# A change to a kernel

A Trainium2 kernel in raw Bass. Each change is traced through the code before it is run; then its result is given, and at the end why.

## The inputs

From the reference program:

~~~python
D_MODEL = 1024
BATCH = 1
SEQ = 1024
DEPTH = 1
CHUNK = 64
PLE_DIM = 256
EPS = 1e-6
LRU_WIDTH = D_MODEL // 2
LRU_BLOCKS = 8
LRU_BLOCK = LRU_WIDTH // LRU_BLOCKS
CONV_WIDTH = 4
LRU_C = 8.0
N_Q_HEADS = 8
N_KV_HEADS = 2
HEAD_DIM = 64
Q_GROUP = N_Q_HEADS // N_KV_HEADS
WINDOW = 128
WINDOW_CHUNKS = WINDOW // CHUNK
ATTN_WIDTH = N_Q_HEADS * HEAD_DIM
KV_WIDTH = N_KV_HEADS * HEAD_DIM
MIX_WIDTH = LRU_WIDTH + ATTN_WIDTH
IN_WIDTH = 2 * LRU_WIDTH + ATTN_WIDTH + 2 * KV_WIDTH
D_FF = 4 * D_MODEL
NEG_INF = -1e30
kernel_name = "hymba_rglru_swa_sink_alibi_block"
_drawn_inputs = setup_inputs
def setup_inputs(seed: int = 0) -> dict:
    key = jax.random.key(seed)
    ks = jax.random.split(key, 24)
    f32 = jnp.float32
    def nrm(k, shape, scale):
        return jax.random.normal(k, shape, f32) * scale
    def gain(k, shape):
        return 1.0 + 0.05 * jax.random.normal(k, shape, f32)
    a0 = jax.random.uniform(ks[10], (DEPTH, LRU_WIDTH), f32, 0.9, 0.999)
    base = a0 ** (1.0 / LRU_C)
    lam = jnp.log(base) - jnp.log1p(-base)
    return {
        "x": nrm(ks[0], (BATCH, SEQ, D_MODEL), 1.0),
        "p": nrm(ks[1], (DEPTH, BATCH, SEQ, PLE_DIM), 1.0),
        "g_mix": gain(ks[2], (DEPTH, D_MODEL)),
        "w_in": nrm(ks[3], (DEPTH, D_MODEL, IN_WIDTH), D_MODEL ** -0.5),
        "w_conv": nrm(ks[4], (DEPTH, CONV_WIDTH, LRU_WIDTH), CONV_WIDTH ** -0.5),
        "b_conv": nrm(ks[5], (DEPTH, LRU_WIDTH), 0.02),
        "w_lru_a": nrm(ks[6], (DEPTH, LRU_BLOCKS, LRU_BLOCK, LRU_BLOCK), LRU_BLOCK ** -0.5),
        "b_lru_a": nrm(ks[7], (DEPTH, LRU_WIDTH), 0.02),
        "w_lru_i": nrm(ks[8], (DEPTH, LRU_BLOCKS, LRU_BLOCK, LRU_BLOCK), LRU_BLOCK ** -0.5),
        "b_lru_i": nrm(ks[9], (DEPTH, LRU_WIDTH), 0.02),
        "lru_lambda": lam,
        "sinks": nrm(ks[11], (DEPTH, N_Q_HEADS), 0.5),
        "g_lru_out": gain(ks[12], (DEPTH, LRU_WIDTH)),
        "g_attn_out": gain(ks[13], (DEPTH, ATTN_WIDTH)),
        "w_out": nrm(ks[14], (DEPTH, MIX_WIDTH, D_MODEL), MIX_WIDTH ** -0.5),
        "g_ffn": gain(ks[15], (DEPTH, D_MODEL)),
        "w_ff1": nrm(ks[16], (DEPTH, D_MODEL, D_FF), D_MODEL ** -0.5),
        "w_ff2": nrm(ks[17], (DEPTH, D_FF, D_MODEL), D_FF ** -0.5),
        "g_ple": gain(ks[18], (DEPTH, D_MODEL)),
        "w_ple_gate": nrm(ks[19], (DEPTH, D_MODEL, D_MODEL), D_MODEL ** -0.5),
        "w_ple_proj": nrm(ks[20], (DEPTH, PLE_DIM, D_MODEL), PLE_DIM ** -0.5),
        "g_final": gain(ks[21], (D_MODEL,)),
    }
def setup_inputs(seed=0):
    import zlib
    import numpy as np
    out = dict(_drawn_inputs(seed))
    spreads = {}
    factors = {'b_lru_a': 21.369, 'b_lru_i': 8.0, 'g_ple': 25.929}
    for name, (base, spread) in spreads.items():
        noise = np.random.default_rng([zlib.crc32(name.encode()), seed]).standard_normal(out[name].shape)
        drawn = base * np.exp(spread * noise) if base else spread * noise
        out[name] = __import__('jax').numpy.asarray(drawn.astype(out[name].dtype))
    for name, factor in factors.items():
        out[name] = (out[name] * factor).astype(out[name].dtype)
    return out
~~~

## The kernel

This version passes the check below. Parts that the changes do not touch are left out, as marked.

~~~python
from contextlib import ExitStack
import numpy as np
import concourse.bass as bass
from concourse import mybir
F32 = mybir.dt.float32
F32R = mybir.dt.float32r
ALU = mybir.AluOpType
ACT = mybir.ActivationFunctionType
AX = mybir.AxisListType
P = 128
SEQ = 1024
D = 1024
KD = D // P
HALF = SEQ // 2
LRU = D // 2
LT = LRU // P
ATT = D // 2
HD = 64
# ... lines 19 to 27 left out
PAD = CHUNK
PIECE = 2048
HP = PIECE // 2
# ... lines 31 to 35 left out
FF_BLOCKS = FF // FF_BLOCK
# ... lines 37 to 39 left out
FF_FIRST = IN_PIECES + OUT_PIECES
GATE_FIRST = FF_FIRST + 2
# ... lines 42 to 50 left out
FIRST_FF = ((1, 2, 0, 3), (4, 5, 1, 2))
GATE_AT = [7, 10, 13, 16]
H_MIX, H_LRU, H_ATT, H_PLE = 0, 16, 24, 32
SS_MIX, SS_LRU, SS_ATT, SS_FFN, SS_PLE, SS_FIN = 0, 2, 4, 6, 8, 10
SQ_TILES = [8, 8, 4, 4, 4, 4, 8, 8, 8, 8] + [12, 4, 4]
SQ_BY = [sum(SQ_TILES[:n + 1]) for n in range(len(SQ_TILES))]
RING = 2
# ... lines 58 to 67 left out
SPLIT_SUMS = (SS_MIX, SS_MIX + 1, SS_ATT, SS_ATT + 1, SS_FFN, SS_PLE, SS_PLE + 1)
PRODUCTS = 7
PLAIN = 2
# ... lines 71 to 82 stand in the diff
                  ("lru_lambda", LT), ("g_lru_out", LT), ("g_attn_out", LT), ("g_ffn", KD), ("g_ple", KD),
                  ("g_final", KD), ("sinks", 8)):
    VEC[_name] = slice(sum(v.stop - v.start for v in VEC.values()), sum(v.stop - v.start for v in VEC.values()) + _n)
NVEC = sum(v.stop - v.start for v in VEC.values())
def build(nc, x, p, vectors, gates_w, w_in, w_out, w_ff1, w_ff2, w_ple_gate, w_ple_proj, alibi, out):
    ctx = ExitStack()
    with ctx:
        KB = 1024
        base = -(-(nc.sbuf_base) // 32) * 32
        def at(name, offset, shape, dt=F32):
            return nc.alloc_sbuf_tensor_at(name, shape, dt, offset=base + offset)
        def sem(name):
            return ctx.enter_context(nc.semaphore(name))
        XT, HH, HL, WH, WL, ST = 0, 32 * KB, 64 * KB, 96 * KB, 112 * KB, 128 * KB
        T, Y, G, Q = 144 * KB, 160 * KB, 176 * KB, 192 * KB
        KV = 208 * KB
        xT = at("xT", XT, [P, KD, SEQ])
        h_hi = at("h_hi", HH, [P, KD, SEQ], F32R)
        h_lo = at("h_lo", HL, [P, KD, SEQ], F32R)
# ... lines 102 to 129 left out
        slot_lo = [at(f"slot_lo{i}", o + 2 * KB, [P, LT, P], F32R)[:, :, :] for i, o in enumerate(slot_at)]
# ... lines 131 to 133 left out
        w2_set = at("w2_set", WH, [P, 2, D])
        late_set = (at("late_set0", T, [P, 2, D]), at("late_set1", T + 8 * KB, [P, 2, D]), at("late_set2", G, [P, 2, D]))
        ring_at = (WL + 8 * KB, WL, WH + 8 * KB, WH, Y, Y + 8 * KB, Q, Q + 8 * KB)
        left_hi = [at(f"left_hi{i}", o, [P, HALF], F32R) for i, o in enumerate(ring_at)]
        left_lo = [at(f"left_lo{i}", o + 2 * KB, [P, HALF], F32R) for i, o in enumerate(ring_at)]
        left_raw = [at(f"left_raw{i}", o + 2 * KB, [P, HALF]) for i, o in enumerate(ring_at)]
# ... lines 140 to 145 stand in the diff
                3: h_lo[:, 0:LT, 0:HALF], 4: at("t4_lo", Q, [P, LT, HALF], F32R)}
        t_raw = {1: raw[0][0], 2: raw[1][0], 3: at("t3_raw", Y, [P, LT, HALF]), 4: raw[1][1]}
        late = at("late", KV, [P, 2, HALF])
        sq3 = at("sq3", KV, [P, RING, HALF])
        pT = at("pT", T + 8 * KB, [P, 2, SEQ])
        pT_hi = at("pT_hi", T, [P, 2, SEQ], F32R)
        pT_lo = at("pT_lo", T + 8 * KB, [P, 2, SEQ], F32R)
# ... lines 153 to 159 left out
        acc2 = at("acc2", KV + 4 * (PAD + SEQ), [P, SEQ])
# ... lines 161 to 182 left out
        bank = [ctx.enter_context(nc.psum_tensor(f"bank{i}", [P, HALF], F32)) for i in range(8)]
# ... lines 184 to 199 left out
        w_high, h_high, sq_done, rms_done, lam_exp, gates_sig, lru_tanh, lru_exp, lru_root = (
            sem(n) for n in ("w_high", "h_high", "sq_done", "rms_done", "lam_exp", "gates_sig", "lru_tanh",
                             "lru_exp", "lru_root"))
        gelu_done, vt_read, exp_done, pt0_read, pp_high, gate_sig, x_scaled = (
            sem(n) for n in ("gelu_done", "vt_read", "exp_done", "pt0_read", "pp_high", "gate_sig", "x_scaled"))
        dve_chain, lam_abs, lam_ready, h_ready, main_free, conv_done, lru_m2, state_done = (
            sem(n) for n in ("dve_chain", "lam_abs", "lam_ready", "h_ready", "main_free", "conv_done", "lru_m2",
                             "state_done"))
        y_done, y_normed, s_read, max_done, den_done, pt1_read, o_read, pads_ready = (
            sem(n) for n in ("y_done", "y_normed", "s_read", "max_done", "den_done", "pt1_read", "o_read",
                             "pads_ready"))
        att_normed, ffn_scaled, ffn_high, ffn_ready = (
            sem(n) for n in ("att_normed", "ffn_scaled", "ffn_high", "ffn_ready"))
        w1_in = (sem("w1_in0"), sem("w1_in1"))
        w1_high, w1_split, s_made, prod_done = (sem(n) for n in ("w1_high", "w1_split", "s_made", "prod_done"))
        w2_in, w2_made, w2_spilled = (sem(n) for n in ("w2_in", "w2_made", "w2_spilled"))
        late_in, late_made = sem("late_in"), sem("late_made")
        p1_read, p5_read, u2_made, c22_made, c12_made, c21_made = (
            sem(n) for n in ("p1_read", "p5_read", "u2_made", "c22_made", "c12_made", "c21_made"))
# ... lines 219 to 226 stand in the diff
        fin_diagonal, fin_spread, fin_kept = (sem(n) for n in ("fin_diagonal", "fin_spread", "fin_kept"))
        y_added, pp_ready, gate_scaled, x_gated, fin_ready = (
            sem(n) for n in ("y_added", "pp_ready", "gate_scaled", "x_gated", "fin_ready"))
        def half(hf):
            return slice(hf * HALF, (hf + 1) * HALF)
# ... lines 232 to 234 left out
            return (w1_quarter(raw, 0), s2_raw, s1_raw, w1_quarter(raw, 1), s4_raw, w1_quarter(raw, 2),
                    w1_quarter(raw, 3))[i]
        def at_block(b, each, more):
# ... lines 238 to 248 stand in the diff
            return w[:, k, m * HALF:(m + 1) * HALF]
# ... lines 250 to 256 stand in the diff
        def total_parts(n):
            tok = span(n)[0]
            if n < SS_LRU:
                return acc[:, tok], mix_total_hi[:, tok], total_lo[:, tok]
            if n < SS_PLE:
                return acc[:, tok], (att_total_hi if n < SS_FFN else ffn_total_hi)[:, tok], total_lo[:, tok]
            return acc2[:, tok], mix_total_hi[:, tok], total2_lo[:, tok]
        def total_rest(eng, n):
            src, hi, lo = total_parts(n)
            eng.wait_ge(total_high, SPLIT_SUMS.index(n) + 1)
            eng.tensor_tensor(lo, src, hi, ALU.subtract).then_inc(total_low, 1)
# ... lines 268 to 336 left out
        def add_square(eng, n, i, ring, total):
            q = SQ_BY[n] - SQ_TILES[n] + i
            if n >= 2 and i == 0:
                eng.wait_ge(ss_done, n - 1)
            eng.wait_ge(sq_done, q + 1)
            if q >= 1:
                eng.wait_ge(sq_used, q)
            dst, src = total[:, span(n)[0]], ring_tile(ring, q)
            if i == 0:
                eng.tensor_copy(dst, src).then_inc(sq_used, 1)
            else:
                eng.tensor_tensor(dst, dst, src, ALU.add).then_inc(sq_used, 1)
        u_b22 = nc.dram_tensor("u_b22", (FF_BLOCKS // 2, 2, P, 2, HALF), F32).ap()
        u_t12 = nc.dram_tensor("u_t12", (FF_BLOCKS // 2, 2, P, 2, HALF), F32).ap()
        u_b21 = nc.dram_tensor("u_b21", (FF_BLOCKS // 2, 2, P, 2, HALF), F32).ap()
# ... lines 352 to 355 left out
        def _(sp):
# ... lines 357 to 395 left out
            def load_w2(src):
                for h in (1, 0):
                    sp.dma_start(w2_set[:, h, :], src[h]).then_inc(w2_in, 16)
# ... lines 399 to 410 left out
            def spill_w2(b, dst):
                sp.wait_ge(w2_made, at_block(b, 4, -8))
                sp.dma_start(dst, w2_set[:, :, :]).then_inc(w2_spilled, 16)
# ... lines 414 to 441 stand in the diff
            load_w1(w1_pairs[1, 0], 0)
            spill_b11((0, 0, 1), u_b11[0, 0])
            spill_t12((0, 0, 1), u_t12[0, 0])
            spill_b21((0, 0, 1), u_b21[0, 0])
            spill_b22((1, 0, 1), u_b22[0, 1])
# ... lines 447 to 493 left out
            spill_t12((15, 0, 1), u_t12[7, 1])
# ... lines 495 to 497 left out
            load_step(5)
            spill_b21((15, 0, 1), u_b21[7, 1])
            load_step(6)
# ... lines 501 to 521 stand in the diff
                    i = (s - 64) // 4
                    load_half(2 * GATE_FIRST + i, w_ple_gate[i // 2, i % 2])
            for i in range(2, GATE_PIECES):
                load_piece(GATE_FIRST + i, w_ple_gate, i)
            out_tiles = out.rearrange("(k p) t -> p k t", p=P)
            for part in range(LAST):
                for pair in range(KD // 2):
                    k = 2 * pair
                    sp.wait_ge(out_ready[k], part + 1)
                    sp.wait_ge(out_ready[k + 1], part + 1)
                    sp.dma_start(out_tiles[:, k:k + 2, tokens(part)], result(slice(k, k + 2), part)
                                 ).then_inc(out_done[pair], 16)
# ... lines 534 to 541 left out
        def _(pool):
# ... lines 543 to 548 left out
            def low(s):
                n, h = place(s)
                pool.wait_ge(w_high, s + 1)
                o = h * HP
                lo, hi = w_lo[:, slot(n), o:o + HP], w_hi[:, slot(n), o:o + HP]
                pool.tensor_tensor(lo, stage[:, s % STAGES, :], hi, ALU.subtract).then_inc(w_split, 1)
# ... lines 555 to 583 left out
            def w1_prepare(b, e, use):
                raw = w1_raw[e]
                a11, a21, a12, a22 = (w1_quarter(raw, q) for q in range(4))
                def low(i):
                    pool.wait_ge(w1_high, at_block(b, PRODUCTS, i + 1 - 2 * PRODUCTS))
                    pool.tensor_tensor(slot_lo[i], w1_left(raw, i), slot_hi[i], ALU.subtract).then_inc(w1_split, 1)
# ... lines 590 to 598 left out
                pool.tensor_tensor(s2_raw, s1_raw, a11, ALU.subtract).then_inc(s_made, 1)
                pool.wait_ge(s_made, at_block(b, 4, -5))
                pool.tensor_tensor(s4_raw, a12, s2_raw, ALU.subtract).then_inc(s_made, 1)
# ... lines 602 to 605 left out
            low(2 * FF_FIRST + 3)
# ... lines 607 to 610 left out
            w1_prepare((15, 0, 1), 1, 32 * 7)
            for s in range(STEPS):
                o = ring_slot(s)
# ... lines 614 to 630 stand in the diff
                m, t, tok, _ = cell(q)
                if m == 0:
                    pool.wait_ge(ss_done, SS_PLE + t + 1)
                pool.wait_ge(sq_done, SQ_BY[SS_FIN - 1] + q + 1)
                pool.wait_ge(sq_used, SQ_BY[SS_FIN - 1] + q)
                dst = acc2[:, tok]
                if m == 0:
                    pool.tensor_copy(dst, cell_square(q)).then_inc(sq_used, 1)
                else:
                    pool.tensor_tensor(dst, dst, cell_square(q), ALU.add).then_inc(sq_used, 1)
# ... lines 641 to 649 left out
        def _(pe):
# ... lines 651 to 654 left out
            def group(g, n, kt, m, hf, k_h, h_first, ready, middle=None):
                cols = PIECE // kt
                o, before = main_bank(g)
# ... lines 658 to 660 left out
                for k in range(kt):
# ... lines 662 to 672 left out
                    last = passes(o, sl[0], sl[1], hh, hl, k == 0, k == kt - 1)
                last.then_inc(main_done, 1)
            def first_half():
# ... lines 676 to 688 left out
                for s in range(4):
# ... lines 690 to 692 left out
                    for k in range(4 * h + (s == 0), 4 * h + 4):
# ... lines 694 to 697 left out
                        for m in range(2):
                            c = k * 256 + m * P
                            last = passes(bank[2 * n + m][:, :], w_hi[:, n, c:c + P], w_lo[:, n, c:c + P],
# ... lines 701 to 703 left out
            def sum_rows(n, total, b):
                if n >= 1:
                    pe.wait_ge(rms_done, n)
                tok, width = span(n)
                if n in SPLIT_SUMS:
                    _, hi, lo = total_parts(n)
                    pe.wait_ge(ones_ready, 1)
                    pe.wait_ge(total_low, SPLIT_SUMS.index(n) + 1)
                    pe.matmul(bank[b][:, 0:width], ones_r[:, :], hi, start=True, stop=False)
                    pe.matmul(bank[b][:, 0:width], ones_r[:, :], lo, start=False, stop=True).then_inc(ss_done, 1)
                else:
                    pe.wait_ge(sq_used, SQ_BY[n])
                    pe.matmul(bank[b][:, 0:width], ones[:, :], total[:, tok], start=True, stop=True
                              ).then_inc(ss_done, 1)
            def gates(j):
                pe.wait_ge(gatew_in, 16)
                pe.wait_ge(conv_done, j + 1)
                for hf in range(2):
# ... lines 722 to 726 left out
                    for i in range(2):
                        for n in range(2):
                            block = gate_block(0, n)
                            last = pe.matmul(bank[4 + 2 * hf + i][gate_block(i, n), :], gate_w[block, i, j, block],
                                             yl(j)[block, half(hf)], start=True, stop=True)
                        last.then_inc(gates_done, 1)
            def turn_v(i):
# ... lines 734 to 739 left out
                for c in range(4 * i, 4 * i + 4):
                    last = pe.transpose(bank[6 + i % 2][:, (c % 4) * P:(c % 4 + 1) * P],
                                        vT[:, c * CHUNK:c * CHUNK + P], ident[:, :])
                last.then_inc(vt_done, 1)
            def scores(u):
# ... lines 745 to 749 left out
                for cp in range(2):
                    c = 2 * u + cp
                    for a in range(2):
                        for g in range(NKV):
                            r = slice(g * HD, (g + 1) * HD)
                            last = pe.matmul(bank[4 + g][:, (2 * cp + a) * P:(2 * cp + a + 1) * P],
# ... lines 756 to 759 left out
            def turn_p(u):
                pe.wait_ge(p_ready, u + 1)
                for g in range(NKV):
# ... lines 763 to 766 left out
                    for i in range(4):
                        last = pe.transpose(bank[6 + g][:, i * P:(i + 1) * P],
                                            prob[:, u % 2, (4 * g + i) * P:(4 * g + i + 1) * P], ident[:, :])
                    last.then_inc(pt_done, 1)
            def values(u):
# ... lines 772 to 777 left out
                for cp in range(2):
                    v, c = v_win(2 * u + cp)
                    for g in range(NKV):
                        last = pe.matmul(bank[3][g * HD:(g + 1) * HD, cp * 256:(cp + 1) * 256],
# ... lines 782 to 831 left out
            def product(b, i):
# ... lines 833 to 841 left out
                for k in range(LT):
                    last = passes(o, slot_hi[i][:, k, :], slot_lo[i][:, k, :], hh[:, k, :], hl[:, k, :],
# ... lines 844 to 846 left out
            for b in range(PLAIN):
                pe.wait_ge(w_split, 2 * (FF_FIRST + b + 1))
                for hf in range(2):
                    if b == 0:
                        pe.wait_ge(main_free, A0 + (14, 16)[hf])
                    elif hf == 1:
                        pe.wait_ge(u_scaled, 2)
                    for k, m in [(k, m) for k in range(KD) for m in range(2)]:
# ... lines 855 to 858 left out
                        last = passes(bank[FIRST_FF[b][2 * hf + m]][:, :], w_hi[:, n, c:c + P], w_lo[:, n, c:c + P],
                                      h_hi[:, k, half(hf)], h_lo[:, k, half(hf)], k == 0, k == KD - 1)
                        if k == KD - 1:
                            last.then_inc(ff1_done, 1)
                        if b == 0 and hf == 0 and m == 1 and k == 6:
                            sum_rows(SS_FFN + 1, acc, 7)
# ... lines 865 to 872 stand in the diff
                    if i == 0:
                        pe.wait_ge(u_scaled, 4 * b - 1)
                    elif i < 4:
                        pe.wait_ge((u2_made, c12_made, c21_made)[i - 1], b - 2)
                    product(b, i)
            for s in range(STEPS):
                i, n = s // FF_BLOCKS, s % FF_BLOCKS
                o = ring_slot(s)
# ... lines 881 to 884 left out
                if n == 0 and i >= 2:
                    pe.wait_ge(y_added, ADDS_BY[i - 2])
                for m in range(LT):
                    if s == 0:
                        pe.wait_ge((u_scaled, u2_made, c12_made, c21_made)[m],
                                   4 * FF_BLOCKS - 1 if m == 0 else FF_BLOCKS - PLAIN)
                    last = passes(bank[4 * (i % 2) + SUM_BANKS[m]][:, :], left_hi[o][:, m * P:(m + 1) * P],
# ... lines 892 to 900 stand in the diff
                if q >= 4:
                    pe.wait_ge(gate_scaled, q - 3)
# ... lines 903 to 909 stand in the diff
                        pe.wait_ge(h_ready, H_PLE + KD * t + i + 1)
                    if middle is not None and i == 1:
                        middle()
                    c = k * 256 + (m % 2) * P
                    last = passes(o, w_hi[:, slot(n), c:c + P], w_lo[:, slot(n), c:c + P],
                                  h_hi[:, k, tok], h_lo[:, k, tok], i == 0, i == KD - 1)
                last.then_inc(gate_done, 1)
            def project(j, m, tok, width):
# ... lines 918 to 921 left out
                if j < KD:
                    o = bank[4 + j % 4]
                    if j == 3:
                        pe.wait_ge(rms_done, SS_PLE + 1)
# ... lines 926 to 931 left out
                for k in range(2):
                    c = k * D + m * P
                    last = passes(o[:, 0:width], pw_hi[:, c:c + P], pw_lo[:, c:c + P],
# ... lines 935 to 973 left out
        def _(act):
            def high(s):
                n, h = place(s)
                act.wait_ge(stage_in[s % STAGES], stage_count(s))
                o = h * HP
                hi = w_hi[:, slot(n), o:o + HP]
                act.activation(hi, stage[:, s % STAGES, :], ACT.Copy).then_inc(w_high, 1)
# ... lines 981 to 997 left out
            def total_head(n):
                src, hi, _ = total_parts(n)
                act.wait_ge(sq_used, SQ_BY[n])
                act.activation(hi, src, ACT.Copy).then_inc(total_high, 1)
# ... lines 1002 to 1210 left out
            def square_b12(b):
                act.wait_ge(u_scaled, at_block(b, 4, 2))
                act.wait_ge(u_summed, at_block(b, 4, 0))
                act.activation(bank[6][:, :], usq[:, 0, :], ACT.Square).then_inc(u_squared, 1)
            def square_b22(b):
                act.wait_ge(u_scaled, at_block(b, 4, 1))
                act.activation(u22[:, 0, :], u22[:, 0, :], ACT.Square).then_inc(u_squared, 1)
            def square_b11(b):
                act.wait_ge(u_scaled, at_block(b, 4, 3))
# ... lines 1220 to 1223 left out
            def square_b21(b):
                act.wait_ge(u_scaled, at_block(b, 4, 4))
                act.wait_ge(u_summed, at_block(b, 4, 2))
# ... lines 1227 to 1240 stand in the diff
                if i in (1, 2, 3, 4):
                    act.wait_ge(s_made, at_block(b, 4, (0, 3, 1, 2, 4)[i] - 8))
                else:
                    act.wait_ge(w1_in[e], use)
                act.activation(slot_hi[i], w1_left(w1_raw[e], i), ACT.Copy).then_inc(w1_high, 1)
            def embedding_high(i):
                if i < 4:
                    act.wait_ge(p_in, 16)
                    act.activation(pT_hi[:, i % 2, half(i // 2)], pT[:, i % 2, half(i // 2)], ACT.Copy
                                   ).then_inc(pp_high, 1)
                else:
                    act.wait_ge(pw_in, 32)
                    o = slice((i - 4) * HP, (i - 3) * HP)
                    act.activation(pw_hi[:, o], pw_raw[:, o], ACT.Copy).then_inc(pw_high, 1)
            def first_bank(b):
                act.wait_ge(prod_done, at_block(b, PRODUCTS, 1 - 2 * PRODUCTS))
                act.wait_ge(u_scaled, at_block(b, 4, 0))
                act.activation(late[:, 1, :], bank[0][:, :], ACT.Copy).then_inc(p1_read, 1)
# ... lines 1259 to 1269 left out
                square_b21(b)
            def step_high(s):
                o = ring_slot(s)
# ... lines 1273 to 1284 stand in the diff
            t_high_part(4)
            first_part(1)
            for hf in range(2):
                act.activation(bank[4 + hf][:, :], r_ffn[:, half(hf)], ACT.Copy).then_inc(r_banked, 1)
            t_high_part(3)
            act.wait_ge(t_ready[3], LT)
# ... lines 1291 to 1301 left out
            step_high(2)
            square_b22((15, 0, 1))
            square_b12((15, 0, 1))
# ... lines 1305 to 1311 stand in the diff
            def keep(m):
                act.wait_ge(ple_done, m + 1)
                act.activation(kept[:, m, :], bank[4 + m % 4][:, :], ACT.Copy).then_inc(pp_kept, 1)
            def gate_high(n):
                high(2 * n)
# ... lines 1317 to 1336 stand in the diff
            for i in range(LT, KD):
                ple_high(i, 1)
                keep(i - 2)
# ... lines 1340 to 1350 left out
            def final_scale(k):
                if k < KD - 1:
                    act.wait_ge(sq_done, SQ_BY[SS_FIN - 1] + CELLS.index((k, 1 if k < 4 else 3)) + 1)
# ... lines 1354 to 1391 left out
        def _(dve):
# ... lines 1393 to 1397 left out
            def split_low(i, src, scale, k, hf):
                dve.wait_ge(h_high, i + 1)
                o, hi = h_lo[:, k, half(hf)], h_hi[:, k, half(hf)]
                if H_ATT <= i < H_PLE:
                    o, hi = by_chunk(o), by_chunk(hi)
# ... lines 1403 to 1407 left out
            def w_low(s):
                n, h = place(s)
                o = h * HP
                dve.wait_ge(w_split, s)
                dve.wait_ge(w_high, s + 1)
                dve.tensor_tensor(w_lo[:, slot(n), o:o + HP], stage[:, s % STAGES, :], w_hi[:, slot(n), o:o + HP],
                                  ALU.subtract).then_inc(w_split, 1)
# ... lines 1415 to 1417 left out
            def evac(g):
# ... lines 1419 to 1428 left out
                src, r = main_bank(g)[0][:, :], r_mix[:, half(hf)]
                if n >= 5:
                    src, r = by_chunk(src), by_chunk(r)
# ... lines 1432 to 1698 left out
            def first_relu(b, j):
                dve.wait_ge(ff1_done, 4 * b + j + 1)
                dst = (usq, u22, late, relu)[j][:, 0, :]
                if b:
                    dve.wait_ge((spilled_t12, spilled_b22, spilled_b11, spilled_b21)[j], 16)
                dve.scalar_tensor_tensor(out=dst, in0=bank[FIRST_FF[b][j]][:, :], scalar=0.0,
                                         in1=r_ffn[:, half(j // 2)], op0=ALU.max, op1=ALU.mult
                                         ).then_inc(u_scaled, 1)
# ... lines 1707 to 1710 left out
            def sum_t1(b):
                dve.wait_ge(u_squared, at_block(b, 4, 3))
                dve.tensor_tensor(usq[:, 0, :], bank[6][:, :], late[:, 0, :], ALU.subtract).then_inc(u_summed, 1)
            def sum_t2(b):
                dve.wait_ge(u_summed, at_block(b, 4, 1))
                dve.tensor_tensor(usq[:, 1, :], bank[7][:, :], u22[:, 1, :], ALU.add).then_inc(u_summed, 1)
            def sum_t4(b):
                dve.wait_ge(u_squared, at_block(b, 4, 4))
                dve.wait_ge(u_summed, at_block(b, 4, 3))
                dve.tensor_tensor(relu[:, 1, :], bank[6][:, :], usq[:, 1, :], ALU.subtract).then_inc(u_summed, 1)
            def t_make(i, k):
                n11, n12, n21, n22 = (raw[0][1][:, k, :], raw[0][0][:, k, :], raw[1][1][:, k, :], raw[1][0][:, k, :])
                if i == 3:
                    dve.wait_ge(ffn_scaled, LT + k + 1)
                    ins = dve.tensor_tensor(t_raw[3][:, k, :], n22, n12, ALU.subtract)
                elif i == 1:
                    dve.wait_ge(ffn_ready, k + 1)
                    dve.wait_ge(ffn_scaled, KD + k + 1)
                    ins = dve.tensor_tensor(t_raw[1][:, k, :], n12, n11, ALU.subtract)
                elif i == 2:
                    dve.wait_ge(ffn_ready, LT + k + 1)
                    dve.wait_ge(t_made[1], k + 1)
                    ins = dve.tensor_tensor(t_raw[2][:, k, :], n22, t_raw[1][:, k, :], ALU.subtract)
                else:
                    dve.wait_ge(ffn_ready, KD + LT + k + 1)
                    dve.wait_ge(t_made[2], k + 1)
# ... lines 1737 to 1768 stand in the diff
                dve.wait_ge(p1_read, at_block(b, 1, -1))
                dve.tensor_tensor(u2, bank[1][:, :], u2, ALU.add).then_inc(u2_made, 1)
                product_over(2)
                dve.wait_ge(u2_made, at_block(b, 1, -1))
                dve.wait_ge(spilled_b22, at_block(b, 16, 0))
                dve.tensor_tensor(c22, bank[3][:, :], u2, ALU.add).then_inc(p5_read, 1)
                if sums:
                    set_sums(1)
                product_over(3)
                dve.wait_ge(p5_read, at_block(b, 1, -1))
                dve.tensor_tensor(c22, bank[2][:, :], c22, ALU.add).then_inc(c22_made, 1)
# ... lines 1780 to 1783 left out
                dve.tensor_tensor(c12, bank[3][:, :], u2, ALU.add).then_inc(c12_made, 1)
                dve.wait_ge(c12_made, at_block(b, 1, -1))
                relu_scale(c12, 0, u_scaled)
                if last:
                    right_low(0)
                    right_low(1)
                sum_t3(b)
                product_over(5)
# ... lines 1792 to 1804 stand in the diff
            def right_low(s):
                o = ring_slot(s)
                dve.wait_ge(right_high, s + 1)
                dve.tensor_tensor(right_lo[o][:, :], right_raw[o][:, :], right_hi[o][:, :], ALU.subtract
                                  ).then_inc(right_ready, 1)
            def product_add(i, j):
                (base, hf), m = QUADRANTS[i][j // LT], j % LT
                if j == 0:
                    step_over(dve, FF_BLOCKS * (i + 1) - 1)
                    if i:
                        dve.wait_ge(y_added, ADDS_BY[i - 1])
                dst = xT[:, base + m, half(hf)]
                dve.tensor_tensor(dst, bank[4 * (i % 2) + SUM_BANKS[m]][:, :], dst, ALU.add).then_inc(y_added, 1)
            def embedding_low(i):
                if i < 4:
                    k, hf = i % 2, i // 2
                    dve.wait_ge(pp_high, i + 1)
                    dve.tensor_tensor(pT_lo[:, k, half(hf)], pT[:, k, half(hf)], pT_hi[:, k, half(hf)],
                                      ALU.subtract).then_inc(pp_ready, 1)
                else:
                    o = slice((i - 4) * HP, (i - 3) * HP)
# ... lines 1826 to 1832 stand in the diff
            w_low(2 * FF_FIRST + 2)
            invert(SS_FFN + 1, r_ffn)
            for k in range(LT):
                t_make(3, k)
            sum_t3((0, 0, 1))
            for k in range(LT):
# ... lines 1839 to 1863 stand in the diff
            dve.wait_ge(r_banked, 2)
            hidden((2, 0, 1), False)
# ... lines 1866 to 1868 left out
            for s in range(3, STEPS):
                right_low(s)
                i, n = s // FF_BLOCKS - 1, s % FF_BLOCKS - 4
# ... lines 1872 to 1893 stand in the diff
                _, _, tok, width = cell(q)
                dve.wait_ge(gate_done, q + 1)
# ... lines 1896 to 2016 left out
~~~

## The check

Each version is built for the chip and then run in the instruction-level simulator with its race detector on. The run must end, and the outputs must be finite and agree with the reference within bounds. A version can fail by a data race, a semaphore race, a deadlock, NaN or inf, wrong values, a read of memory that it has not written, or a refusal by the build. The simulator fills memory that was never written with NaN and refuses most reads of bytes that still belong to an earlier tile.

## Change 1, to the kernel above

~~~diff
--- before.py
+++ after.py
@@ -71,12 +71,13 @@
 STEPS = PRODUCTS * FF_BLOCKS
 NARROW = STEPS - FF_BLOCKS
 SUM_BANKS = (0, 1, 3, 2)
-QUADRANTS = (((LT, 0), (0, 0), (LT, 1), (0, 1)), ((LT, 0), (0, 0), (LT, 1)), ((LT, 0), (0, 0)), ((LT, 0), (LT, 1)),
-             ((0, 0),), ((LT, 1),), ((0, 1),))
+QUADRANTS = (((LT, 0), (0, 0), (LT, 1), (0, 1)), ((0, 1),), ((LT, 0), (0, 0), (LT, 1)), ((LT, 0), (0, 0)),
+             ((LT, 0), (LT, 1)), ((0, 0),), ((LT, 1),))
 ADDS = [LT * len(q) for q in QUADRANTS]
 ADDS_BY = [sum(ADDS[:i + 1]) for i in range(PRODUCTS)]
 LATE_SETS = (13, 14, 15)
-FF_ORDER = tuple(range(LT, KD)) + tuple(range(LT))
+PLE_ORDER = (tuple(range(LT, KD)) + tuple(range(LT)), tuple(range(KD)))
+T_BANKS = (0, 3)
 WARM, WARM_END = 9, 7
 VEC = {}
 for _name, _n in (("g_mix", KD), ("w_conv", 4 * LT), ("b_conv", LT), ("b_lru_a", LT), ("b_lru_i", LT),
@@ -140,6 +141,14 @@
         right_hi = [at(f"right_hi{i}", o + 4 * KB, [P, HALF], F32R) for i, o in enumerate(ring_at)]
         right_lo = [at(f"right_lo{i}", o + 6 * KB, [P, HALF], F32R) for i, o in enumerate(ring_at)]
         right_raw = [at(f"right_raw{i}", o + 6 * KB, [P, HALF]) for i, o in enumerate(ring_at)]
+        h_raw = at("h_raw", HL, [P, KD, SEQ])
+        for k in (LT, LT + 2):
+            left_hi.append(h_hi[:, k, HALF:SEQ])
+            left_lo.append(h_lo[:, k, HALF:SEQ])
+            left_raw.append(h_raw[:, k, HALF:SEQ])
+            right_hi.append(h_hi[:, k + 1, HALF:SEQ])
+            right_lo.append(h_lo[:, k + 1, HALF:SEQ])
+            right_raw.append(h_raw[:, k + 1, HALF:SEQ])
         t_hi = {1: at("t1_hi", G + 8 * KB, [P, LT, HALF], F32R), 2: at("t2_hi", T, [P, LT, HALF], F32R),
                 3: h_hi[:, 0:LT, 0:HALF], 4: at("t4_hi", Q + 8 * KB, [P, LT, HALF], F32R)}
         t_lo = {1: at("t1_lo", G, [P, LT, HALF], F32R), 2: at("t2_lo", T + 8 * KB, [P, LT, HALF], F32R),
@@ -219,8 +228,8 @@
         u_scaled, u_squared, u_summed = sem("u_scaled"), sem("u_squared"), sem("u_summed")
         spilled_b22, spilled_t12, spilled_b21, spilled_b11 = (
             sem(n) for n in ("spilled_b22", "spilled_t12", "spilled_b21", "spilled_b11"))
-        r_banked, step_done = sem("r_banked"), sem("step_done")
-        ring_in = [sem(f"ring_in{i}") for i in range(8)]
+        r_banked, t_banked, step_done = sem("r_banked"), sem("t_banked"), sem("step_done")
+        ring_in = [sem(f"ring_in{i}") for i in range(10)]
         left_high, left_ready, right_high, right_ready = (
             sem(n) for n in ("left_high", "left_ready", "right_high", "right_ready"))
         t_made, t_high, t_ready = ({i: sem(f"{n}{i}") for i in (1, 2, 3, 4)} for n in ("t_made", "t_high", "t_ready"))
@@ -238,11 +247,13 @@
             first, reg, step = b
             return each * step * reg + (each * first + more)
         def ring_slot(s):
-            return s % 8 if s < NARROW else 4 + s % 4
+            return s % 8 if s < NARROW else 4 + (s - NARROW) % 6
         def ring_before(s):
-            return s - 8 if s < NARROW else s - 4
+            return s - 8 if s < NARROW else s - 4 if s < NARROW + 4 else s - 6 if s >= NARROW + 6 else None
         def ring_count(s):
-            return 32 * (s // 8 + 1 if s < NARROW else NARROW // 8 + (s - NARROW) // 4 + 1)
+            if s < NARROW:
+                return 32 * (s // 8 + 1)
+            return 32 * ((NARROW // 8 if ring_slot(s) < 8 else 0) + (s - NARROW) // 6 + 1)
         def step_over(eng, s):
             eng.wait_ge(step_done, s + 1)
         def w2_quarter(w, m, k):
@@ -250,7 +261,7 @@
         def tile_added(i, base, hf, m):
             return ADDS_BY[i] - ADDS[i] + LT * QUADRANTS[i].index((base, hf)) + m + 1
         def tile_final(eng, k, hf):
-            i = {(LT, 0): 3, (0, 0): 4, (LT, 1): 5, (0, 1): 6}[(k // LT * LT, hf)]
+            i = {(LT, 0): 4, (0, 0): 5, (LT, 1): 6, (0, 1): 1}[(k // LT * LT, hf)]
             eng.wait_ge(y_added, tile_added(i, k // LT * LT, hf, k % LT))
         def right(i, h, t):
             return (h[:, 0:LT, half(1)], t[2], t[1], t[3], h[:, LT:KD, half(0)], h[:, LT:KD, half(1)], t[4])[i]
@@ -414,28 +425,28 @@
             def load_step(s):
                 i, n = s // FF_BLOCKS, s % FF_BLOCKS
                 o, g, e = ring_slot(s), n // 2, n % 2
-                if s >= 8:
+                if s >= 8 and ring_before(s) is not None:
                     step_over(sp, ring_before(s))
-                if i in (0, 5, 6):
-                    k, m = {0: (0, 0), 5: (1, 1), 6: (1, 0)}[i]
+                if i in (0, 1, 6):
+                    k, m = {0: (0, 0), 1: (1, 0), 6: (1, 1)}[i]
                     src = w_ff2[n, k, :, m * HALF:(m + 1) * HALF]
                 else:
-                    k, m = {1: (0, 0), 2: (1, 1), 3: (0, 1), 4: (1, 0)}[i]
+                    k, m = {2: (0, 0), 3: (1, 1), 4: (0, 1), 5: (1, 0)}[i]
                     sp.wait_ge(w2_spilled, 16 * (n + 1))
                     src = w2_sums[(n + 1) // 2, (n + 1) % 2, :, k, m * HALF:(m + 1) * HALF]
                 sp.dma_start(left_raw[o][:, :], src).then_inc(ring_in[o], 16)
                 if i == 0:
                     sp.wait_ge(spilled_b11, 16 * (n + 1))
                     src = u_b11[g, e]
-                elif i in (1, 2):
+                elif i in (2, 3):
                     sp.wait_ge(spilled_t12, 16 * (n + 1))
-                    src = u_t12[g, e, :, 2 - i, :]
-                elif i in (3, 4):
+                    src = u_t12[g, e, :, 3 - i, :]
+                elif i in (4, 5):
                     sp.wait_ge(spilled_b22, 16 * (n + 1))
-                    src = u_b22[g, e, :, 4 - i, :]
+                    src = u_b22[g, e, :, 5 - i, :]
                 else:
                     sp.wait_ge(spilled_b21, 16 * (n + 1))
-                    src = u_b21[g, e, :, 6 - i, :]
+                    src = u_b21[g, e, :, i // 6, :]
                 sp.dma_start(right_raw[o][:, :], src).then_inc(ring_in[o], 16)
             spill_b22((0, 0, 1), u_b22[0, 0])
             sp.wait_ge(ff1_done, 4)
@@ -501,21 +512,21 @@
             load_step(7)
             for s in range(8, STEPS):
                 load_step(s)
-                if s in (8, 10, 12):
-                    i = (s - 8) // 2
+                if s in (8, 12, 16):
+                    i = (s - 8) // 4
                     n = LATE_SETS[i]
                     for h in range(2):
                         sp.dma_start(late_set[i][:, h, :], w_ff2[n, h]).then_inc(late_in, 16)
-                if s in (22, 24, 27):
-                    i = (22, 24, 27).index(s)
+                if s in (36, 40, 46):
+                    i = (36, 40, 46).index(s)
                     n = LATE_SETS[i]
                     sp.wait_ge(late_made, 4 * i + 4)
                     sp.wait_ge(w2_spilled, 16 * n)
                     sp.dma_start(w2_sums[(n + 1) // 2, (n + 1) % 2], late_set[i][:, :, :]).then_inc(w2_spilled, 16)
-                if s == 36:
+                if s == 52:
                     sp.wait_ge(w2_spilled, 16 * FF_BLOCKS)
                     sp.dma_start(pT[:, :, :], p.rearrange("(k q) t -> q k t", q=P)).then_inc(p_in, 16)
-                if s == 38:
+                if s == 54:
                     for h in range(2):
                         sp.dma_start(pw_raw[:, h * HP:(h + 1) * HP], w_ple_proj[0, h]).then_inc(pw_in, 16)
                 if 64 <= s < 80 and s % 4 == 0:
@@ -614,17 +625,15 @@
                 pool.wait_ge(left_high, s + 1)
                 pool.tensor_tensor(left_lo[o][:, :], left_raw[o][:, :], left_hi[o][:, :], ALU.subtract
                                    ).then_inc(left_ready, 1)
-                if 76 <= s < 84 and s % 2 == 0:
-                    add_square(pool, SS_PLE, (s - 76) // 2, sq3, acc2)
                 if 92 <= s < 100 and s % 2 == 0:
-                    add_square(pool, SS_PLE, LT + (s - 92) // 2, sq3, acc2)
-                if s == 100:
+                    add_square(pool, SS_PLE, (s - 92) // 2, sq3, acc2)
+                if s in (99, 101):
+                    low(2 * GATE_FIRST + (s == 101))
+                if 106 <= s < 110:
+                    add_square(pool, SS_PLE, LT + s - 106, sq3, acc2)
+                if s == 111:
                     total_rest(pool, SS_PLE)
-                if s in (102, 104):
-                    low(2 * GATE_FIRST + (s == 104))
-                if 106 <= s < 110:
-                    add_square(pool, SS_PLE + 1, s - 106, sq3, acc2)
-            for i in range(LT, KD):
+            for i in range(KD):
                 add_square(pool, SS_PLE + 1, i, sq3, acc2)
             total_rest(pool, SS_PLE + 1)
             def final_add(q):
@@ -865,8 +874,8 @@
             for i in range(PRODUCTS):
                 if i < 4:
                     pe.wait_ge(u_scaled, (3, 7, 4, 8)[i])
-                if i in (1, 2, 3, 6):
-                    pe.wait_ge(t_ready[(0, 2, 1, 3, 0, 0, 4)[i]], LT)
+                if i < 4:
+                    pe.wait_ge(t_ready[(4, 2, 1, 3)[i]], LT)
                 product(2, i)
             with pe.Fori(3, FF_BLOCKS) as b:
                 for i in range(PRODUCTS):
@@ -892,9 +901,8 @@
                                   left_lo[o][:, m * P:(m + 1) * P], right_hi[o][:, :], right_lo[o][:, :], n == 0,
                                   n == FF_BLOCKS - 1)
                 last.then_inc(step_done, 1)
-                if s == 107:
-                    pe.wait_ge(y_added, ADDS_BY[5])
-                    sum_rows(SS_PLE, acc2, 7)
+            pe.wait_ge(y_added, ADDS_BY[5])
+            sum_rows(SS_PLE, acc2, 7)
             def gate(q, middle=None):
                 m, t, tok, width = cell(q)
                 n = GATE_FIRST + m // 2
@@ -903,7 +911,7 @@
                 elif q >= 2:
                     pe.wait_ge(pp_kept, 4 + q)
                 o = bank[GATE_BANKS[q % 4]][:, 0:width]
-                for i, k in enumerate(FF_ORDER):
+                for i, k in enumerate(PLE_ORDER[t > 0]):
                     if m % 2 == 0 and i == 0:
                         pe.wait_ge(w_split, 2 * n + 2)
                     if m == 0:
@@ -1227,14 +1235,23 @@
                 act.activation(bank[6][:, :], relu[:, 0, :], ACT.Square)
                 act.activation(relu[:, 0, :], relu[:, 0, :], ACT.Square).then_inc(u_squared, 1)
             first_part(0)
-            def t_high_part(i):
-                for k in range(LT):
+            def t_high_part(i, tiles=range(LT)):
+                for k in tiles:
                     act.wait_ge(t_made[i], k + 1)
                     if i == 3 and k == 0:
                         act.wait_ge(ff1_done, 6)
                     if i == 2:
                         act.wait_ge(ffn_ready, KD + k + 1)
                     act.activation(t_hi[i][:, k, :], t_raw[i][:, k, :], ACT.Copy).then_inc(t_high[i], 1)
+                    if i == 3:
+                        continue
+                    n = LT * (1, 2, 4).index(i) + k
+                    if n < 2:
+                        act.wait_ge(u_scaled, 3 + n)
+                    else:
+                        act.wait_ge(t_ready[(1, 2, 4)[(n - 2) // LT]], (n - 2) % LT + 1)
+                    act.wait_ge(t_high[i], k + 1)
+                    act.activation(bank[T_BANKS[n % 2]][:, :], t_hi[i][:, k, :], ACT.Copy).then_inc(t_banked, 1)
             def w1_high_part(b, e, use, i):
                 if b != (2, 0, 1):
                     act.wait_ge(prod_done, at_block(b, PRODUCTS, i + 1 - 3 * PRODUCTS))
@@ -1273,12 +1290,13 @@
                 act.wait_ge(ring_in[o], ring_count(s))
                 act.activation(left_hi[o][:, :], left_raw[o][:, :], ACT.Copy).then_inc(left_high, 1)
                 act.activation(right_hi[o][:, :], right_raw[o][:, :], ACT.Copy).then_inc(right_high, 1)
-            t_high_part(1)
             square_b11((0, 0, 1))
+            t_high_part(1, (0, 1))
             act.wait_ge(ff1_done, 4)
             act.wait_ge(w_split, 2 * (FF_FIRST + 2))
             w1_high_part((2, 0, 1), 0, 32, 0)
             square_b21((0, 0, 1))
+            t_high_part(1, (2, 3))
             t_high_part(2)
             for i in range(1, 5):
                 w1_high_part((2, 0, 1), 0, 32, i)
@@ -1305,7 +1323,7 @@
             square_b11((15, 0, 1))
             square_b21((15, 0, 1))
             def ple_high(i, hf):
-                k = FF_ORDER[i]
+                k = PLE_ORDER[hf][i]
                 tile_final(act, k, hf)
                 split_high(H_PLE + KD * hf + i, xT[:, k, half(hf)], v_ple[:, k:k + 1], k, hf)
                 square(SQ_BY[SS_PLE + hf] - 8 + i, sq3, xT[:, k, half(hf)])
@@ -1317,20 +1335,19 @@
                 high(2 * n + 1)
             for s in range(3, STEPS):
                 step_high(s)
-                if 40 <= s < 46:
-                    embedding_high(s - 40)
-                if 74 <= s < 82 and s % 2 == 0:
-                    ple_high((s - 74) // 2, 0)
+                if 56 <= s < 62:
+                    embedding_high(s - 56)
                 if 90 <= s < 98 and s % 2 == 0:
-                    ple_high(LT + (s - 90) // 2, 0)
-                if s == 99:
-                    total_head(SS_PLE)
-                if 100 <= s < 104:
-                    if s == 100:
+                    ple_high((s - 90) // 2, 0)
+                if 98 <= s < 102:
+                    if s == 98:
                         step_over(act, NARROW - 5)
-                    high(2 * GATE_FIRST + s - 100)
+                    high(2 * GATE_FIRST + s - 98)
                 if 104 <= s < 108:
-                    ple_high(s - 104, 1)
+                    ple_high(LT + s - 104, 0)
+            total_head(SS_PLE)
+            for i in range(LT):
+                ple_high(i, 1)
             root(SS_PLE, 7, r_mix, D)
             keep(0)
             keep(1)
@@ -1737,32 +1754,32 @@
                     ins = dve.tensor_tensor(t_raw[4][:, k, :], n21, t_raw[2][:, k, :], ALU.subtract)
                 ins.then_inc(t_made[i], 1)
             def t_low(i, k):
-                dve.wait_ge(t_high[i], k + 1)
-                dve.tensor_tensor(t_lo[i][:, k, :], t_raw[i][:, k, :], t_hi[i][:, k, :], ALU.subtract
-                                  ).then_inc(t_ready[i], 1)
+                if i == 3:
+                    dve.wait_ge(t_high[i], k + 1)
+                else:
+                    dve.wait_ge(t_banked, LT * (1, 2, 4).index(i) + k + 1)
+                hi = t_hi[i][:, k, :] if i == 3 else bank[T_BANKS[k % 2]][:, :]
+                dve.tensor_tensor(t_lo[i][:, k, :], t_raw[i][:, k, :], hi, ALU.subtract).then_inc(t_ready[i], 1)
             def relu_scale(c, hf, made):
                 dve.scalar_tensor_tensor(out=c, in0=c, scalar=0.0, in1=bank[4 + hf][:, :], op0=ALU.max, op1=ALU.mult
                                          ).then_inc(made, 1)
-            def w2_pair(w, i, ready, made, before):
+            def w2_sum(w, i, made):
                 a11, a21, a12, a22 = (w2_quarter(w, 0, 0), w2_quarter(w, 1, 0), w2_quarter(w, 0, 1),
                                       w2_quarter(w, 1, 1))
-                if i == 0:
-                    ready()
-                    dve.tensor_tensor(a22, a21, a22, ALU.add).then_inc(made, 1)
-                    dve.wait_ge(made, before(1))
-                    dve.tensor_tensor(a21, a11, a21, ALU.subtract).then_inc(made, 1)
-                else:
-                    dve.wait_ge(made, before(2))
-                    dve.tensor_tensor(a11, a22, a11, ALU.subtract).then_inc(made, 1)
-                    dve.wait_ge(made, before(3))
-                    dve.tensor_tensor(a12, a12, a11, ALU.subtract).then_inc(made, 1)
+                out, one, other, op = ((a22, a21, a22, ALU.add), (a21, a11, a21, ALU.subtract),
+                                       (a11, a22, a11, ALU.subtract), (a12, a12, a11, ALU.subtract))[i]
+                dve.tensor_tensor(out, one, other, op).then_inc(made, 1)
             def hidden(b, sums=True, last=False):
                 u2, c22, c12, c11, c21 = late[:, 1, :], u22[:, 0, :], usq[:, 0, :], late[:, 0, :], relu[:, 0, :]
                 def product_over(i):
                     dve.wait_ge(prod_done, at_block(b, PRODUCTS, i + 1 - 2 * PRODUCTS))
-                def set_sums(i):
-                    w2_pair(w2_set, i, lambda: dve.wait_ge(w2_in, at_block(b, 32, -64)), w2_made,
-                            lambda n: at_block(b, 4, n - 12))
+                def set_sums(pair):
+                    for i in (2 * pair, 2 * pair + 1):
+                        if i == 0:
+                            dve.wait_ge(w2_in, at_block(b, 32, -64))
+                        else:
+                            dve.wait_ge(w2_made, at_block(b, 4, i - 12))
+                        w2_sum(w2_set, i, w2_made)
                 if sums:
                     set_sums(0)
                 product_over(1)
@@ -1792,13 +1809,16 @@
                 dve.wait_ge(spilled_b11, at_block(b, 16, 0))
                 dve.scalar_tensor_tensor(out=c11, in0=bank[0][:, :], scalar=0.0, in1=r_ffn[:, half(1)], op0=ALU.max,
                                          op1=ALU.mult).then_inc(u_scaled, 1)
-                if last:
-                    right_low(2)
-                sum_t1(b)
-                sum_t2(b)
+                if not last:
+                    sum_t1(b)
+                    sum_t2(b)
                 product_over(6)
                 dve.wait_ge(spilled_b21, at_block(b, 16, 0))
                 dve.tensor_tensor(c21, bank[2][:, :], u2, ALU.add).then_inc(c21_made, 1)
+                if last:
+                    right_low(2)
+                    sum_t1(b)
+                    sum_t2(b)
                 dve.wait_ge(c21_made, at_block(b, 1, -1))
                 relu_scale(c21, 1, u_scaled)
                 sum_t4(b)
@@ -1826,7 +1846,7 @@
                     dve.wait_ge(pw_high, i - 3)
                     dve.tensor_tensor(pw_lo[:, o], pw_raw[:, o], pw_hi[:, o], ALU.subtract).then_inc(pw_ready, 1)
             def ple_low(i, hf):
-                k = FF_ORDER[i]
+                k = PLE_ORDER[hf][i]
                 split_low(H_PLE + KD * hf + i, xT[:, k, half(hf)], v_ple[:, k:k + 1], k, hf)
             first_relu(0, 1)
             first_relu(0, 0)
@@ -1839,25 +1859,25 @@
                 t_make(1, k)
             first_relu(0, 2)
             first_relu(0, 3)
-            for k in range(LT):
-                t_make(2, k)
+            for i in (2, 4):
+                for k in range(LT):
+                    t_make(i, k)
             sum_t1((0, 0, 1))
             sum_t2((0, 0, 1))
             for k in range(LT):
-                t_make(4, k)
+                t_low(1, k)
             sum_t4((0, 0, 1))
-            for i in (1, 2):
-                for k in range(LT):
-                    t_low(i, k)
+            for k in range(LT):
+                t_low(2, k)
             first_relu(1, 1)
             first_relu(1, 0)
             for k in range(LT):
                 t_low(4, k)
             sum_t3((1, 0, 1))
+            first_relu(1, 2)
+            first_relu(1, 3)
             for k in range(LT):
                 t_low(3, k)
-            first_relu(1, 2)
-            first_relu(1, 3)
             sum_t1((1, 0, 1))
             sum_t2((1, 0, 1))
             sum_t4((1, 0, 1))
@@ -1872,22 +1892,24 @@
                 if i >= 0 and 0 <= n < ADDS[i] // 2:
                     product_add(i, 2 * n)
                     product_add(i, 2 * n + 1)
-                if 13 <= s < 19:
-                    k = (s - 13) // 2
-                    w2_pair(late_set[k], (s - 13) % 2, lambda: dve.wait_ge(late_in, 96), late_made, lambda c: 4 * k + c)
-                if 42 <= s < 48:
-                    embedding_low(s - 42)
-                if 75 <= s < 83 and s % 2 == 1:
-                    ple_low((s - 75) // 2, 0)
+                if 28 <= s < 36 or 38 <= s < 42:
+                    j = s - 28 if s < 36 else s - 30
+                    if j == 0:
+                        dve.wait_ge(late_in, 32 * len(LATE_SETS))
+                    else:
+                        dve.wait_ge(late_made, j)
+                    w2_sum(late_set[j // 4], j % 4, late_made)
+                if 58 <= s < 64:
+                    embedding_low(s - 58)
                 if 91 <= s < 99 and s % 2 == 1:
-                    ple_low(LT + (s - 91) // 2, 0)
-                if 105 <= s < 109:
-                    ple_low(s - 105, 1)
-                if s in (109, 110):
-                    w_low(2 * GATE_FIRST + 2 + s - 109)
+                    ple_low((s - 91) // 2, 0)
+                if s in (103, 105):
+                    w_low(2 * GATE_FIRST + 2 + (s == 105))
+                if 106 <= s < 110:
+                    ple_low(LT + s - 106, 0)
             for j in range(LT):
                 product_add(PRODUCTS - 1, j)
-            for i in range(LT, 6):
+            for i in range(6):
                 ple_low(i, 1)
             invert(SS_PLE, r_mix)
             def gate_scale(q):
~~~

### Trace

1. Hunks in order.
 - Constants: `QUADRANTS` moves product (0,1) from place 6 to place 1. `PLE_ORDER` replaces `FF_ORDER`, and `T_BANKS = (0, 3)` is new.
 - Ring: slots 8 and 9 lie on `h_hi`/`h_lo`, k 4 to 7, tokens HALF to SEQ, with `h_raw` over HL.
 - Semaphores: `t_banked`, and `ring_in` grows to 10.
 - Helpers: `ring_slot`, `ring_before`, `ring_count`, `tile_final`.
 - SP: `load_step` sources, late-set times, `pT` and `pw_raw` times.
 - Pool: PLE squares, `low` at 99 and 101, `total_rest` at 111.
 - PE: `t_ready` waits, `sum_rows` after the loop, gate order.
 - ACT: `t_high_part` copies into banks 0 and 3; PLE schedule.
 - DVE: `t_low` reads the bank; `w2_sum`; order in `hidden(last)` and in the first blocks; PLE schedule.

2. Is the product renumbering consistent?
 - Old 6 used w(1,0) and u_b21 index 0. New 1 has `1: (1, 0)` and `i // 6` = 0.
 - Old 5 used (1,1), index 1. New 6 has `6: (1, 1)` and 6//6 = 1.
 - Old 1 to 4 become 2 to 5 with indices `3 - i` and `5 - i`, so the same data.
 - ADDS = 16, 4, 12, 8, 8, 4, 4, total 56 as before.
 - `tile_final`: (LT,0) last occurs at 4, (0,0) at 5, (LT,1) at 6, (0,1) at 1. All match.

3. Ring counts.
 - Steps 96 to 111 take slots 4,5,6,7,8,9,4,5,6,7,8,9,4,5,6,7.
 - Before 96 to 99, slots 4 to 7 last held 92 to 95, which is `s - 4`. From 102 on the predecessor is `s - 6`.
 - Slot 4: step 92 counts 12·32, 96 counts 13·32, 102 counts 14·32, 108 counts 15·32.
 - Slot 8: step 100 counts 32, 106 counts 64. The counts agree.

4. Steps 100 and 101 load without a `step_over` of their own. Can the DMA overwrite live h bytes?
 - SP already waited for step 95 at step 99, and `hidden` products precede step 0 on PE, so those readers are finished.
 - PLE half 0 writes only tokens below HALF.
 - PLE half 1 reaches k = 4 to 7 only through `ple_high(4..7, 1)`. `tile_final` there needs product 6, added after step 111, while the slots end at 107.
 - `ple_high(0..3, 1)` writes k 0 to 3, disjoint. The `tile_final` wait is what keeps k 4 to 7 apart from the slots.
 - The `h_raw` bytes are written by the DMA before ACT reads them.

5. Late sets.
 - Loads follow steps 8, 12 and 16, after `step_over` of 0, 4 and 8, so the t tiles at T and G are dead.
 - DVE waits `late_in` 96, then runs j = 0 to 7 at s 28 to 35 and 8 to 11 at 38 to 41. Each j waits `late_made` j, which orders even same-engine reads.
 - SP at 36 waits `late_made` 4 (DVE 31), at 40 waits 8 (DVE 35), at 46 waits 12 (DVE 41). Every needed ring step is already loaded.
 - First need: s=45 (n=13) wants 224, met by the spill at 36. s=46 wants 240, met at 40. s=47 wants 256, met at 46. No cycle.
 - `pT` loads at 52 after 256; `embedding_high` waits `p_in` at 56.

6. Banks 0 and 3 for the t tiles.
 - `FIRST_FF[0]` puts j=2 in bank 0 and j=3 in bank 3, drained at u_scaled 3 and 4. n=0 waits 3, n=1 waits 4.
 - n=2 waits `t_ready[1]` 1, n=5 waits 4, n=6 waits `t_ready[2]` 1, n=11 waits `t_ready[4]` 2. Each is the reader of the same bank two earlier, and k%2 equals n%2.
 - Block 1 uses banks 4,5,1,2.
 - `product(2,0)` now waits `t_ready[4]` 4, after every bank read.
 - DVE has one PSUM and one SBUF input, which the Trainium skill's PSUM page allows; the ACT write is fp32.

7. Does the ACT/DVE interleave close a cycle?
 - ACT: b11 square, t1 k 0 and 1, w1 part 0, b21 square, t1 k 2 and 3, t2.
 - DVE: relus, `t_make` 2 and 4, sum_t1, sum_t2, `t_low(1)`, sum_t4, `t_low(2)`.
 - sum_t1 needs u_squared 3, given before t1. The b21 square needs u_summed 2, given before `t_low(1)`. `t_low(1,2)` needs t_banked 3, after the b21 square.
 - ACT n=7 needs `t_ready[2]` 2, with sum_t4 already satisfied by u_squared 4.
 - t4: n=10 needs `t_low(4,0)`, behind `first_relu(1,1)` and `(1,0)`. These need PE block 1, which has no printed wait on ACT's t4, and spills that need only earlier sums.
 - `t_low(3)` now follows `first_relu(1,2)` and `(1,3)`, still before `sum_t1((1, 0, 1))`, so ACT's wait on `t_ready[3]` is met.
 - The residency of G before `t_low(1)` lies partly in omitted lines.

8. `hidden` last: sum_t1 and sum_t2 move behind c21. c21 reads bank 2 and `late[:, 1]` and writes `relu[:, 0]`; the sums use `usq`, bank 6, bank 7, `late[:, 0]` and `u22[:, 1]`. The b21 square still waits u_summed. Banks 4 to 7 at step 16 are held by `right_low(16)`, later in DVE order.

9. PLE tail.
 - `tile_final(LT,0)` is added by DVE at 84 to 87, before ACT 90. (0,0) is added at 100 and 101, before ACT 104.
 - Squares: ACT 106 needs the add of index 4, Pool at 106, which needs only `step_high(106)`, issued just before. ACT 107 is alike.
 - `high` at 98 waits step 91, the last user of slots 0 to 3. Pool `low` at 99 and 101 precedes `w_low` at 103 and 105, which waits `w_split`.
 - `total_rest` at Pool 111 waits for ACT's `total_head` after the loop. That needs adds finished at 109.
 - `sum_rows` on bank 7 waits ADDS_BY[5].
 - DVE `ple_low` 0 to 5 precedes `invert`. ACT reaches `ple_high(5,1)` after `keep(2)`, and only project 3 needs rms_done. No cycle.
 - Gate waits at m=0 follow `PLE_ORDER[t > 0]`, matching the order of `h_ready`.

10. Weighing. Every changed count agrees and no wait is left unmet. The riskiest new access is the ring over `h_hi`/`h_lo`, closed by `tile_final(act, k, hf)`; next is the banked t copy, closed by the `t_ready` waits. The residual risk is in omitted layout lines. The forecast is a pass.

Verdict before the run: it passes the check (chance of passing: 84 in 100).

### Result

The version passed the check. It also gave the right result on a Trainium2 chip.

## Why change 1 passed

A near version failed with a data race:

~~~text
RaceCondition: Single-core race (core 0)
READ(t1_hi_151) without proper synchronization with prior op WRITE(t1_hi_151) which is Activation instruction #286, but this READ is only synchronized with Activation instructions through #283.
Prior Instruction I-6455 : ACT Activation wait:S[u_scaled]>=3 out=[dt.float32r@t1_hi_151_set:[[2048, 128], [1, 512]]] in=[dt.float32@raw00_73_set:[[2048, 128], [1, 512]], 0, 1, 0] func=ActivationFunctionType.Copy 
Current Instruction I-6457 : ACT Activation wait:S[t_made1]>=1 out=[dt.float32@bank0_set:[[512, 128], [1, 512]]] in=[dt.float32r@t1_hi_151_set:[[2048, 128], [1, 512]], 0, 1, 0] func=ActivationFunctionType.Copy  update:S[t_high1]++1
~~~

From that version to this one:

~~~diff
--- before.py
+++ after.py
@@ -229,5 +229,5 @@
         spilled_b22, spilled_t12, spilled_b21, spilled_b11 = (
             sem(n) for n in ("spilled_b22", "spilled_t12", "spilled_b21", "spilled_b11"))
-        r_banked, step_done = sem("r_banked"), sem("step_done")
+        r_banked, t_banked, step_done = sem("r_banked"), sem("t_banked"), sem("step_done")
         ring_in = [sem(f"ring_in{i}") for i in range(10)]
         left_high, left_ready, right_high, right_ready = (
@@ -1243,6 +1243,6 @@
                     if i == 2:
                         act.wait_ge(ffn_ready, KD + k + 1)
+                    act.activation(t_hi[i][:, k, :], t_raw[i][:, k, :], ACT.Copy).then_inc(t_high[i], 1)
                     if i == 3:
-                        act.activation(t_hi[i][:, k, :], t_raw[i][:, k, :], ACT.Copy).then_inc(t_high[i], 1)
                         continue
                     n = LT * (1, 2, 4).index(i) + k
@@ -1251,7 +1251,6 @@
                     else:
                         act.wait_ge(t_ready[(1, 2, 4)[(n - 2) // LT]], (n - 2) % LT + 1)
-                    act.activation(t_hi[i][:, k, :], t_raw[i][:, k, :], ACT.Copy)
-                    act.wait_ge(t_made[i], k + 1)
-                    act.activation(bank[T_BANKS[n % 2]][:, :], t_hi[i][:, k, :], ACT.Copy).then_inc(t_high[i], 1)
+                    act.wait_ge(t_high[i], k + 1)
+                    act.activation(bank[T_BANKS[n % 2]][:, :], t_hi[i][:, k, :], ACT.Copy).then_inc(t_banked, 1)
             def w1_high_part(b, e, use, i):
                 if b != (2, 0, 1):
@@ -1756,5 +1755,8 @@
                 ins.then_inc(t_made[i], 1)
             def t_low(i, k):
-                dve.wait_ge(t_high[i], k + 1)
+                if i == 3:
+                    dve.wait_ge(t_high[i], k + 1)
+                else:
+                    dve.wait_ge(t_banked, LT * (1, 2, 4).index(i) + k + 1)
                 hi = t_hi[i][:, k, :] if i == 3 else bank[T_BANKS[k % 2]][:, :]
                 dve.tensor_tensor(t_lo[i][:, k, :], t_raw[i][:, k, :], hi, ALU.subtract).then_inc(t_ready[i], 1)
~~~

The easiest place to break is the new pair in `t_high_part`. ACT writes `t_hi[i][:, k, :]`, then reads the same tile on the same engine to fill `bank[T_BANKS[n % 2]]`. `act.wait_ge(t_high[i], k + 1)` stands between them, and the increment it waits for sits on the write itself.

The near version put no increment on that write and waited for `t_made[i]` instead, which DVE raises. That count had already been met before the write. Its message names exactly this pair: I-6455 writes `t1_hi_151` from `raw00_73`, and I-6457 reads it into `bank0` under `wait:S[t_made1]>=1`. The read is synchronized only through Activation instruction #283, while the write is #286.

The rule comes from the message: issue order on ACT does not order a read after a write. The Trainium skill's Vector-engine page agrees, saying AWS's compiler treats a same-engine read-after-write as needing a semaphore.

`t_high` now marks the first copy, so the bank copy counts on `t_banked`. `t_low` waits for `t_banked` at `LT * (1, 2, 4).index(i) + k + 1`, so DVE reads a filled bank. For `i == 3` there is no bank copy and `t_high` still serves.

The trace in hindsight. Step 6 came nearest: it closed bank reuse through the `t_ready` waits and checked the operands. It never tested ACT's read of `t_hi` just after ACT's write, the hazard of the near version, so the deciding `act.wait_ge(t_high[i], k + 1)` goes unnamed.

Step 9 is false at "`tile_final(LT,0)` is added by DVE at 84 to 87": (LT,0) comes first in product 4 and is added at 84 and 85; 86 and 87 add (LT,1). The order before ACT 90 still holds.

Step 7 left the residency of G, and step 8's "held by `right_low(16)`" the PE wait, to left-out lines. The result settles both doubts for this version.

To carry over. When a change adds an ACT copy that reads a tile ACT has just written, check that the read waits for a count that shows this write complete, such as one the write itself increments, or that an explicit drain stands between them; another engine's earlier count does not do.
